# A change to a kernel

A Trainium2 kernel in raw Bass. Each change is traced through the code before it is run; then its result is given, and at the end why.

## The inputs

From the reference program:

~~~python
D_MODEL = 1024
BATCH = 1
SEQ = 512
DEPTH = 1
CTX_LEN = 256
GRID_W = 64
D_MIX = D_MODEL
HEAD_DIM = 64
FT_GROUPS = 4
FT_GDIM = 64
FT_CH = FT_GROUPS * FT_GDIM
ATT_HQ = 8
ATT_HKV = 2
ATT_GROUP = ATT_HQ // ATT_HKV
ATT_CH = ATT_HQ * HEAD_DIM
DN_HEADS = 4
DN_DIM = 64
DN_CH = DN_HEADS * DN_DIM
CONV_K = 3
CONV_CH = 3 * DN_CH
CHUNK = 64
QBLK = 128
D_FF = 4 * D_MODEL
ROPE_THETA = 10000.0
AXIS_DIM = HEAD_DIM // 2
ROT_PAIRS = AXIS_DIM // 2
EPS = 1e-6
_S_F = FT_CH
_S_AQ = _S_F + ATT_CH
_S_AK = _S_AQ + ATT_HKV * HEAD_DIM
_S_AV = _S_AK + ATT_HKV * HEAD_DIM
_S_DQKV = _S_AV + CONV_CH
_S_DZ = _S_DQKV + DN_CH
PROJ = _S_DZ + 4 * DN_HEADS
SPLITS = (_S_F, _S_AQ, _S_AK, _S_AV, _S_DQKV, _S_DZ)
DEPTH_2 = 2
N_HEADS = 8
ATTN_WIDTH = N_HEADS * HEAD_DIM
CONV_CH_2 = 512
CONV_K_2 = 31
D_FF_2 = 2816
D_PLE = 256
Q_BLOCK = 128
FFN_RES = 0.5
Q0 = 0
K0 = Q0 + ATTN_WIDTH
V0 = K0 + ATTN_WIDTH
F0 = V0 + ATTN_WIDTH
C0 = F0 + N_HEADS
GA0 = C0 + 2 * CONV_CH_2
GC0 = GA0 + D_MODEL
def setup_inputs(seed=0):
    out = dict(first_inputs(seed))
    for name, value in second_inputs(seed + 1).items():
        if name != "x":
            out[name + "_2"] = value
    return out
def setup_inputs(seed=0):
    import zlib
    import numpy as np
    out = dict(_drawn_inputs(seed))
    spreads = {}
    factors = {'ctx': 4.828,
     'norm1_g': 8.0,
     'norm2_g': 5.708,
     'q_norm_g': 8.0,
     'k_norm_g': 8.0,
     'a_log': 3.214,
     'o_norm_g': 22.813,
     'conv_b_2': 33.328,
     'g_ff2_2': 9.245,
     'g_ple_2': 43.48,
     'g_ff1_2': 8.0,
     'g_mix_2': 8.0,
     'b_f_2': 8.0,
     'g_conv_2': 8.0}
    for name, (base, spread) in spreads.items():
        noise = np.random.default_rng([zlib.crc32(name.encode()), seed]).standard_normal(out[name].shape)
        drawn = base * np.exp(spread * noise) if base else spread * noise
        out[name] = jnp.asarray(drawn.astype(out[name].dtype))
    for name, factor in factors.items():
        out[name] = (out[name] * factor).astype(out[name].dtype)
    return out
~~~

## The kernel

This version passes the check below. Parts that the changes do not touch are left out, as marked.

~~~python
from contextlib import ExitStack
import numpy as np
import concourse.bass as bass
import concourse.mybir as mybir
F32 = mybir.dt.float32
F32R = mybir.dt.float32r
BF16 = mybir.dt.bfloat16
ALU = mybir.AluOpType
AF = mybir.ActivationFunctionType
AX = mybir.AxisListType.X
KB = 1024
EPS = 1e-6
NEG = -1e30
class Bound:
    def activation(self, *a, **k):
        return lambda eng: eng.activation(*a, **k)
    def dma_start(self, *a, **k):
        return lambda eng: eng.dma_start(*a, **k)
    def matmul(self, *a, **k):
        return lambda eng: eng.matmul(*a, **k)
    def memset(self, *a, **k):
        return lambda eng: eng.memset(*a, **k)
    def reciprocal(self, *a, **k):
        return lambda eng: eng.reciprocal(*a, **k)
    def scalar_tensor_tensor(self, *a, **k):
        return lambda eng: eng.scalar_tensor_tensor(*a, **k)
    def tensor_copy(self, *a, **k):
        return lambda eng: eng.tensor_copy(*a, **k)
    def tensor_reduce(self, *a, **k):
        return lambda eng: eng.tensor_reduce(*a, **k)
    def tensor_scalar(self, *a, **k):
        return lambda eng: eng.tensor_scalar(*a, **k)
    def tensor_tensor(self, *a, **k):
        return lambda eng: eng.tensor_tensor(*a, **k)
    def tensor_tensor_scan(self, *a, **k):
        return lambda eng: eng.tensor_tensor_scan(*a, **k)
    def transpose(self, *a, **k):
        return lambda eng: eng.transpose(*a, **k)
BOUND = Bound()
class Queue:
    def __init__(self, sem, chain):
        self.sem, self.chain, self.n, self.ops = sem, chain, 0, []
    def __call__(self, fn, *marks, sig=True):
        marks = [m for m in marks if m is not None]
        if self.chain and self.n:
            marks.append((self.sem, self.n))
        self.ops.append((marks, fn(BOUND), (self.sem, 1) if sig else None))
        if sig:
            self.n += 1
        return (self.sem, self.n)
    def dma(self, fn, sem, *marks):
        self.ops.append(([m for m in marks if m is not None], fn(BOUND), (sem, 16)))
    def emit(self, eng):
        seen = {}
        for marks, fn, sig in self.ops:
            need = {}
            for s, v in marks:
                if seen.get(id(s), (s, 0))[1] < v:
                    need[id(s)] = (s, max(v, need.get(id(s), (s, 0))[1]))
            for k, (s, v) in need.items():
                eng.wait_ge(s, v)
# ... lines 62 to 65 left out
class Slots:
    def __init__(self, n):
        self.n, self.at, self.free, self.held = n, 0, [[] for _ in range(n)], set()
    def take(self):
        i = next(k % self.n for k in range(self.at, self.at + self.n) if k % self.n not in self.held)
        self.at = i + 1
        self.held.add(i)
        m, self.free[i] = self.free[i], []
        return i, m
    def give(self, i, *marks):
        self.held.discard(i)
        self.free[i] += marks
VCOLS = {}
_at = 0
# ... lines 80 to 82 left out
    VCOLS[_n] = (_at, _w)
    _at += _w
NV = _at
def build(nc, D, out):
    ctx = ExitStack()
    Z0 = 16512
    def sb(name, shape, dt, kb):
        off = Z0 + int(kb * KB)
        assert off % 32 == 0
        return nc.alloc_sbuf_tensor_at(name, shape, dt, offset=off)
    def sem(name):
        return ctx.enter_context(nc.semaphore(name))
    PE, DVE, ACT, POOL = (Queue(sem(n), n != "s_pe") for n in ("s_pe", "s_dve", "s_act", "s_pool"))
    SP = Queue(None, False)
    PS = ctx.enter_context(nc.psum_tensor("PS", [128, 8, 512], F32))
    XT = sb("XT", [128, 8, 512], F32, 0)
    HS = sb("HS", [128, 8, 2, 512], F32R, 16)
    RAW = sb("RAW", [128, 4, 1024], F32, 48)
    SPL = sb("SPL", [128, 4, 2, 1024], F32R, 64)
    ident = sb("ident", [128, 128], F32, 192)
    ones = sb("ones", [128, 128], F32, 192.5)
    onesbd = sb("onesbd", [128, 128], F32, 193)
    idb = sb("idb", [128, 128], BF16, 193.5)
    causal = sb("causal", [128, 128], BF16, 193.75)
    madd = sb("madd", [128, 2, 128], BF16, 194)
    TMP = sb("TMP", [128, 3, 512], F32, 194.5)
    ACC = sb("ACC", [128, 512], F32, 200.5)
    R = sb("R", [128, 512], F32, 202.5)
    VEC = sb("VEC", [128, NV], F32, 204.5)
    MOD = sb("MOD", [128, 48, 2], F32, 205.875)
    COL = sb("COL", [128, 5, 48], F32, 206.375)
    def vec(name, j=0, n=1):
        a = VCOLS[name][0] + j
        return VEC[:, a:a + n]
    def load(dst, src, name, *marks):
        s = sem(name)
        SP.dma(lambda e: e.dma_start(dst, src), s, *marks)
        return (s, 16)
    banks = [[] for _ in range(8)]
    held_banks = set()
    turn = [0, 0]
    def at_bank(*bs):
        m = []
        for b in bs:
            assert b not in held_banks
            held_banks.add(b)
            m += banks[b]
            banks[b] = []
        return m
    def pair():
        k = next(k for k in range(turn[0], turn[0] + 4)
                 if not {2 * (k % 4), 2 * (k % 4) + 1} & held_banks)
        turn[0] = k + 1
        b = 2 * (k % 4)
        return b, at_bank(b, b + 1)
    def single():
        k = next(k for k in range(turn[1], turn[1] + 8) if k % 8 not in held_banks)
        turn[1] = k + 1
        return k % 8, at_bank(k % 8)
    def free_bank(b, *marks):
        held_banks.discard(b)
        banks[b] += marks
    tmp = Slots(3)
    plan = []
    ld = [sem(f"s_ld{i}") for i in range(4)]
    raw_free = [[] for _ in range(4)]
    spl_free = [[] for _ in range(4)]
    loaded, parts = [], []
    used = [0]
    def issue_load():
        i = len(loaded)
        src, nk, ncol = plan[i]
        s = i % 4
        dst = RAW[:, s, 0:nk * ncol]
        SP.dma(lambda e: e.dma_start(dst, src), ld[s], *raw_free[s])
        loaded.append((ld[s], 16 * (i // 4 + 1)))
    def issue_split():
# ... lines 160 to 165 left out
        m1 = ACT(lambda e: e.activation(hi, raw, AF.Copy), loaded[i], *spl_free[s])
        m2 = (POOL if i in on_pool else DVE)(lambda e: e.tensor_tensor(lo, raw, hi, ALU.subtract), m1, *spl_free[s])
# ... lines 168 to 171 left out
    def piece(src):
        i = used[0]
        assert plan[i][0] is src, (i, plan[i][1:])
        used[0] += 1
        while len(parts) < min(i + 4, len(plan)):
            issue_split()
        return i % 4, parts[i]
    def ff(j, n):
        return [(j + a, min(4, n - a)) for a in range(0, n, 4)]
    pieces_of = {}
    on_pool = set()
    def plan_pieces(key, src, nk, k0=0):
        out_ = []
        for a in range(0, nk, 4):
            b = min(4, nk - a)
            p = (src[:, k0 + a:k0 + a + b, :], b, 256)
            if key[0] == "mod" and key[1] >= 8:
                on_pool.add(len(plan))
            plan.append(p)
            out_.append(p)
        pieces_of[key] = out_
    def plan_one(key, src, nk, ncol):
        p = (src, nk, ncol)
        plan.append(p)
        pieces_of[key] = [p]
    W = D
    MODORD = list(range(8, 24))
# ... lines 199 to 215 left out
    def plan_ff(l, w1, w2):
        for a, b in C2:
            for j in range(a, b):
                plan_pieces((w1, l, j), W[w1][l, j], 8)
                plan_pieces((w1, l, 11 + j), W[w1][l, 11 + j], 8)
            for j in range(4):
                plan_pieces((w2, l, a, j), W[w2][l, j], 2 * (b - a), 2 * a)
# ... lines 223 to 240 left out
    PASSES = ((0, 0), (0, 1), (1, 0))
# ... lines 242 to 244 left out
    def tick(n=1):
        due, soon[:] = soon[:], []
        for fn in due:
            fn()
        for _ in range(n):
            for q in (behind, aside):
                if q and next(q[0], None) is None:
                    q.pop(0)
    def catch_up():
        while behind or aside or soon:
            tick()
    def products(key, uses, ncol=256):
# ... lines 257 to 260 left out
        for pi, p in enumerate(ps):
# ... lines 262 to 265 left out
            for u, (rhs, rmarks, cols, bks, bmarks) in enumerate(uses):
                for b in range(nb):
                    o = PS[0:min(128, ncol), bks[b], cols[0]:cols[1]] if ncol >= 128 else PS[0:ncol, bks[b], cols[0]:cols[1]]
                    for k in range(nk):
                        for x, y in PASSES:
                            st = first and k == 0 and (x, y) == (0, 0)
                            sp = final and k == nk - 1 and (x, y) == (1, 0)
                            l_ = w[x][:, k, b * 128:b * 128 + 128] if ncol >= 128 else w[x][:, k, 0:ncol]
                            r_ = rhs(k0 + k, y)
                            sig = (k == nk - 1 and (x, y) == (1, 0))
                            marks = [mark] if (u == 0 and b == 0 and k == 0 and (x, y) == (0, 0)) else []
                            if b == 0 and (x, y) == (0, 0) and rmarks:
                                marks.append(rmarks[k0 + k])
                            if st:
                                marks += bmarks
                            m = PE(lambda e, o=o, l_=l_, r_=r_, st=st, sp=sp: e.matmul(o, l_, r_, start=st, stop=sp),
                                   *marks, sig=sig)
                    if final:
                        done[u][b] = m
# ... lines 285 to 288 left out
    def hs_rhs(T, n=512, c0=0):
        return lambda k, y: T[:, k, y, c0:c0 + n]
    def dense(key, rhs, rmarks, evac, ncol=256, banks_at=None):
        if banks_at is None:
            b, bm = pair() if ncol == 256 else single()
        else:
            b, bm = banks_at, at_bank(banks_at, banks_at + 1)
        d = products(key, [(rhs, rmarks, (0, 512), (b, b + 1), bm)], ncol)[0]
        for i in range(2 if ncol == 256 else 1):
            r = evac(i, PS[:, b + i, :] if ncol == 256 else PS[0:ncol, b + i, :], d[i])
            if r is not None:
                free_bank(b + i, *r)
        return d[-1] if ncol == 256 else d[0]
    def split_act(T, j, src, mark, wmarks=(), n=512, scale=1.0):
        m = ACT(lambda e: e.activation(T[:, j, 0, 0:n], src, AF.Copy), mark, *wmarks)
        return DVE(lambda e: e.tensor_tensor(T[:, j, 1, 0:n], src, T[:, j, 0, 0:n], ALU.subtract), m)
    def rsqrt_rows(dst, src, mark, scale):
        m = DVE(lambda e: e.tensor_scalar(dst, src, scale, EPS, ALU.mult, ALU.add), mark)
        m = ACT(lambda e: e.activation(dst, dst, AF.Sqrt), m)
        return DVE(lambda e: e.reciprocal(dst, dst), m)
    stat = {"acc": None}
    def stats_add(j, src, mark, acc=ACC, n=512):
        s, fm = tmp.take()
        t = TMP[:, s, 0:n]
        m = ACT(lambda e: e.activation(t, src, AF.Square), mark, *fm)
        if j == 0:
            m = DVE(lambda e: e.tensor_copy(acc[:, 0:n], t), m, stat["acc"])
        else:
            m = DVE(lambda e: e.tensor_tensor(acc[:, 0:n], acc[:, 0:n], t, ALU.add), m)
        tmp.give(s, m)
        return m
    def stats_end(mark, dst=R, acc=ACC, n=512, width=1024):
        b, bm = single()
        o = PS[:, b, 0:n]
        m = PE(lambda e: e.matmul(o, ones[:, :], acc[:, 0:n], start=True, stop=True), mark, *bm)
        stat["acc"] = m
        m = rsqrt_rows(dst[:, 0:n], o, m, 1.0 / width)
        free_bank(b, m)
        return m
    def prep(j, gname, T, mark, wmarks):
        m = ACT(lambda e: e.activation(T[:, j, 0, :], XT[:, j, :], AF.Copy, scale=vec(gname, j)), mark, *wmarks)
        m = DVE(lambda e: e.scalar_tensor_tensor(out=T[:, j, 1, :], in0=XT[:, j, :], scalar=vec(gname, j),
                                                 in1=T[:, j, 0, :], op0=ALU.mult, op1=ALU.subtract), m)
        return m, stats_add(j, XT[:, j, :], mark)
    C4 = sb("C4", [128, 8, 4], F32R, 207.375)
    CSI = sb("CSI", [128, 8, 2], F32, 207.5)
    SEL = sb("SEL", [4, 2], F32, 207.625)
    XC = sb("XC", [128, 8, 256], F32, 112)
    HC = sb("HC", [128, 8, 2, 256], F32R, 96)
# ... lines 338 to 348 left out
    m = ACT(lambda e: e.activation(C4[:, :, 0:2], CSI[:, :, :], AF.Copy), m)
    m_c4 = DVE(lambda e: e.tensor_tensor(C4[:, :, 2:4], CSI[:, :, :], C4[:, :, 0:2], ALU.subtract), m)
    m_sel = DVE(lambda e: e.tensor_tensor(SEL[:, :], ident[0:4, 0:2], ident[0:4, 2:4], ALU.add), m_id)
    mod_mark = {}
    def mod(j):
# ... lines 354 to 356 left out
        for p in pieces_of[("mod", j)]:
            slot, (mark, hi, lo) = piece(p[0])
            for k in range(p[1]):
                for x, w in enumerate((hi, lo)):
                    st, sp = k0 + k == 0 and x == 0, k0 + k == 7 and x == 1
                    done = PE(lambda e: e.matmul(PS[0:4, b, 0:256], C4[:, k0 + k, :], w[:, k, :], start=st, stop=sp),
                              mark, m_c4, *(bm if st else []), sig=(k == p[1] - 1 and x == 1))
            spl_free[slot] = [done]
            k0 += p[1]
# ... lines 366 to 369 left out
        def columns():
            for i in range(2):
                m2 = PE(lambda e: e.matmul(PS[:, b, 2 * i:2 * i + 2], row[:, 128 * i:128 * i + 128], SEL[:, :],
                                           start=True, stop=True), m, m_sel)
            tmp.give(s, m2)
            m3 = DVE(lambda e: e.tensor_tensor(MOD[:, 2 * j:2 * j + 2, :], PS[:, b, 0:4].rearrange("p (a c) -> p a c", c=2),
                                               vec("bmod", 2 * j, 2).unsqueeze(2).to_broadcast([128, 2, 2]), ALU.add), m2, m_vec)
            free_bank(b, m3)
            mod_mark[j] = m3
        soon.append(columns)
    RC = sb("RC", [128, 256], F32, 120)
    ACC2 = sb("ACC2", [128, 256], F32, 121)
    SCG = sb("SCG", [128, 8, 2], F32, 122)
# ... lines 383 to 398 left out
    m_sc = DVE(lambda e: e.tensor_tensor(SCG[:, :, :], SCG[:, :, :],
                                         vec("n1", 0, 8).unsqueeze(2).to_broadcast([128, 8, 2]), ALU.mult), m)
    def modulate(T, rows, rr, n, *marks):
        done, late = [], None
        for j, (x, gain, shift) in enumerate(rows):
# ... lines 404 to 408 left out
            def second(j=j, t=t, shift=shift, m=m, s=s):
                m2 = DVE(lambda e: e.scalar_tensor_tensor(out=T[:, j, 1, 0:n], in0=t, scalar=shift,
                                                          in1=T[:, j, 0, 0:n], op0=ALU.add, op1=ALU.subtract), m)
                tmp.give(s, m2)
                done.append(m2)
# ... lines 414 to 420 left out
    BR = sb("BR", [16, 768], F32, 185)
    TRI = sb("TRI", [128, 2, 128], F32, 184)
# ... lines 423 to 426 left out
    m1 = DVE(lambda e: e.tensor_copy(BR[:, 512:768], PS[0:16, b, 0:256]), d[0][0])
    m2 = DVE(lambda e: e.tensor_copy(BR[:, 0:512], PS[0:16, b + 1, :]), d[1][0])
    free_bank(b, m1)
    free_bank(b + 1, m2)
    CT = sb("CT", [128, 5, 48], F32, 191)
# ... lines 432 to 434 left out
    G = {}
# ... lines 436 to 479 left out
        G.update(gc=m_gc, col=m_col, bneg=m_bneg, beta=m_beta)
    aside.append(gate_columns(m1, m2))
    XD = sb("XD", [128, 6, 772], F32, 112)
    KBD = sb("KBD", [128, 2, 12, 128], F32, 153)
    QBD = sb("QBD", [128, 2, 8, 128], F32, 165)
    KTK = sb("KTK", [128, 2, 12, 128], F32, 173)
    VST = sb("VST", [128, 2, 12, 64], F32, 185)
    FT = sb("FT", [128, 2, 512], F32, 131)
    AQ = sb("AQ", [128, 4, 512], F32, 135)
    KT = sb("KT", [128, 768], F32, 143)
    VT = sb("VT", [128, 768], F32, 146)
    DZ = sb("DZ", [128, 2, 512], F32, 149)
# ... lines 492 to 496 left out
        POOL(lambda e, tv=tv: e.memset(tv[0:64, :, 64:128], 0.0))
        m_zero = POOL(lambda e, tv=tv: e.memset(tv[64:128, :, 0:64], 0.0))
    def both_dense(j, evac):
        b, bm = pair()
        b2, bm2 = pair()
        d = products(("in", j), [(hs_rhs(HC, 256), hc_marks, (0, 256), (b2, b2 + 1), bm2),
                                 (hs_rhs(HS), hx_marks, (0, 512), (b, b + 1), bm)])
        for i in range(2):
            m1 = evac(i, PS[:, b2 + i, 0:256], d[0][i], True)
            m2 = evac(i, PS[:, b + i, :], d[1][i], False)
            free_bank(b2 + i, m1)
            free_bank(b + i, m2)
    CV = sb("CV", [128, 770], F32, 200.5)
    VB = sb("VB", [128, 12, 128], F32, 112)
    xd_marks = [[None, None] for _ in range(6)]
    cv_free = [hx_marks[-1], m_r, m_rc]
    def evac_xd(blk):
        def ev(i, ps, m, is_ctx):
            o = XD[:, blk + i, 515:771] if is_ctx else XD[:, blk + i, 1:513]
            r = ACT(lambda e: e.activation(o, ps, AF.Copy), m, hx_marks[-1], hc_marks[-1])
            xd_marks[blk + i][0 if is_ctx else 1] = r
            return [r] if False else r
        return ev
# ... lines 520 to 607 left out
    CS = sb("CS", [128, 2, 512], F32, 102)
    RT = sb("RT", [128, 3, 128], F32, 106)
# ... lines 610 to 645 left out
    def turn_values(mark):
        b, bm = pair()
        for t in range(6):
            m = PE(lambda e: e.transpose(PS[:, b + t // 4, 128 * (t % 4):128 * (t % 4) + 128],
                                         VT[:, 128 * t:128 * t + 128], ident[:, :]), mark, *bm)
        yield 1
        src = PS[:, b:b + 2, :].rearrange("p a n -> p (a n)")[:, 0:768]
        m = ACT(lambda e: e.activation(VT[:, :], src, AF.Copy), m)
        free_bank(b, m)
        free_bank(b + 1, m)
        qk_done["v"] = m
# ... lines 657 to 664 left out
    def evac_kv(i, ps, m, is_ctx):
        T = (KT, VT)[i]
        o = T[:, 512:768] if is_ctx else T[:, 0:512]
        kv_marks.append(ACT(lambda e: e.activation(o, ps, AF.Copy), m))
        return kv_marks[-1]
# ... lines 670 to 679 left out
    def evac_to(T, blk, key):
        def ev(i, ps, m):
            func = AF.Silu if key == "z" else AF.Copy
            r = ACT(lambda e: e.activation(T[:, blk + i, :], ps, func), m)
            out_marks[(key, blk + i)] = r
            if key == "q":
                aside.append(head_norm(T[:, blk + i, :], 512, "qn", 0.125, r, ("q", blk + i)))
            return [r]
        return ev
# ... lines 689 to 694 left out
    PQK = sb("PQK", [128, 2, 2, 8, 128], F32, 16)
    YF = sb("YF", [128, 2, 2, 12, 128], F32, 96)
    OO = sb("OO", [128, 2, 8, 64], F32, 32)
    MSK = sb("MSK", [128, 2, 6, 128], BF16, 128)
    SETS = [[sb(f"st{a}{i}", [128, 4, 128], F32, base + 2 * i) for i in range(4)]
# ... lines 700 to 702 left out
    def bc_col(col, n=128):
        return col.unsqueeze(2).to_broadcast([128, col.shape[1], n])
    def bc_mat(mat, n=4):
        return mat.unsqueeze(1).to_broadcast([128, n, 128])
# ... lines 707 to 709 left out
    def inverse(a, dd, hp, q):
        E_, LT, T_, P_ = SETS[a]
        cs = slice(24 * dd + 12 * hp + 4 * q, 24 * dd + 12 * hp + 4 * q + 4)
        Y = YF[:, dd, hp, 4 * q:4 * q + 4, :]
        flat = lambda t: t.rearrange("p c n -> p (c n)")
        m = DVE(lambda e: e.tensor_tensor(P_[:, :, :], bc_mat(ident[:, :]), bc_col(gc[:, cs]), ALU.mult),
                *phase, *set_free[a])
# ... lines 717 to 721 left out
        b1, bm = single()
        PE(lambda e: e.matmul(PS[:, b1, :], onesbd[:, :], flat(P_[:, :, :]), start=True, stop=False), m, *bm)
        m = PE(lambda e: e.matmul(PS[:, b1, :], idb[:, :], bc_mat(madd[:, dd, :]), start=False, stop=True), *m_bf)
        b3, bm = single()
        for c in range(4):
            k = KBD[:, hp, 4 * q + c, :]
            m3 = PE(lambda e, c=c, k=k: e.matmul(PS[:, b3, 128 * c:128 * c + 128], k, k, start=True, stop=True),
                    bd_marks[("k", hp)], *bm)
        yield 1
        m = DVE(lambda e: e.tensor_tensor(E_[:, :, :], PS[:, b1, :].rearrange("p (c n) -> p c n", n=128),
                                          bc_col(gc[:, cs]), ALU.subtract), m)
        free_bank(b1, m)
        m_e = ACT(lambda e: e.activation(E_[:, :, :], E_[:, :, :], AF.Exp), m)
        m = DVE(lambda e: e.tensor_tensor(P_[:, :, :], bc_mat(ident[:, :]), bc_col(beta[:, cs]), ALU.mult), m, m_beta)
        yield 1
        b2, bm = single()
        m2 = PE(lambda e: e.matmul(PS[:, b2, :], onesbd[:, :], flat(P_[:, :, :]), start=True, stop=True), m, *bm)
        if q < 2:
            b4, bm = single()
            for c in range(4):
                m4 = PE(lambda e, c=c: e.matmul(PS[:, b4, 128 * c:128 * c + 128], KBD[:, hp, 4 * q + c, :],
                                                QBD[:, hp, 4 * q + c, :], start=True, stop=True),
                        bd_marks[("q", hp)], *bm)
        yield 1
        m = DVE(lambda e: e.tensor_tensor(flat(LT[:, :, :]), flat(E_[:, :, :]), PS[:, b3, :], ALU.mult), m_e, m3)
        free_bank(b3, m)
        m = DVE(lambda e: e.tensor_tensor(flat(LT[:, :, :]), flat(LT[:, :, :]), PS[:, b2, :], ALU.mult), m2)
        free_bank(b2, m)
        if q < 2:
            o = PQK[:, dd, hp, 4 * q:4 * q + 4, :]
            mq = DVE(lambda e: e.tensor_tensor(flat(o), flat(E_[:, :, :]), PS[:, b4, :], ALU.mult), m4)
            free_bank(b4, mq)
            pq_marks[(dd, hp, q)] = mq
            m = mq
        starting.pop()
        def level(lv, mark):
            return POOL(lambda e: e.tensor_tensor(E_[:, :, :], LT[:, :, :], bc_mat(MSK[:, dd, lv, :]), ALU.mult), mark)
        m1 = POOL(lambda e: e.tensor_tensor(T_[:, :, :], LT[:, :, :], bc_mat(MSK[:, dd, 0, :]), ALU.mult), m, m_msk)
        my = DVE(lambda e: e.tensor_tensor(Y, bc_mat(ident[:, :]), T_[:, :, :], ALU.subtract), m1)
        ml = level(1, m)
        yield 1
        b1, bm = single()
        for c in range(4):
            m = PE(lambda e, c=c: e.transpose(PS[:, b1, 128 * c:128 * c + 128], Y[:, c, :], ident[:, :]), my, *bm)
        mt = ACT(lambda e: e.activation(flat(T_[:, :, :]), PS[:, b1, :], AF.Copy), m)
        free_bank(b1, mt)
        yield 1
        for lv in range(1, 6):
            b1, bm = single()
            for c in range(4):
                m = PE(lambda e, c=c, b1=b1: e.matmul(PS[:, b1, 128 * c:128 * c + 128], E_[:, c, :], T_[:, c, :],
                                                      start=True, stop=True), ml, mt, *bm)
            if lv < 5:
                ml = level(lv + 1, m)
            mp = ACT(lambda e, b1=b1: e.activation(flat(P_[:, :, :]), PS[:, b1, :], AF.Copy), m)
            free_bank(b1, mp)
            yield 1
            while len(held_banks) > 6:
                yield 1
            b2, bm = single()
            for c in range(4):
                m = PE(lambda e, c=c, b2=b2: e.matmul(PS[:, b2, 128 * c:128 * c + 128], P_[:, c, :], Y[:, c, :],
                                                      start=True, stop=True), mp, my, *bm)
            if lv < 5:
                b3, bm = single()
                for c in range(4):
                    m3 = PE(lambda e, c=c, b3=b3: e.matmul(PS[:, b3, 128 * c:128 * c + 128], Y[:, c, :], P_[:, c, :],
                                                           start=True, stop=True), *bm)
                mt = DVE(lambda e, b3=b3: e.tensor_tensor(flat(T_[:, :, :]), flat(T_[:, :, :]), PS[:, b3, :],
                                                          ALU.subtract), m3)
                free_bank(b3, mt)
                m = m3
            my = DVE(lambda e, b2=b2: e.tensor_tensor(flat(Y), flat(Y), PS[:, b2, :], ALU.subtract), m)
            free_bank(b2, my)
            yield 1
        set_free[a] = [my]
        y_marks[(dd, hp, q)] = my
    def alternate(streams):
        live = [s for s in streams]
        while live:
            live = [s for s in live if next(s, None) is not None]
    def chained(a, jobs):
        for j in jobs:
            yield from inverse(a, *j)
    SC = [[sb(f"sc{i}{k}", [128, 64], F32, 44 + i + 0.25 * k) for k in range(4)] for i in range(4)]
    VN = [sb(f"vn{i}", [128, 64], F32, 202.5 + 0.25 * i) for i in range(4)]
    m_o = DVE(lambda e: e.memset(OO[:, :, :, :], 0.0), *phase)
    o_marks = []
    def scan(i, dd, hp):
        S, VBc, RR, VE = SC[i]
        V2 = VN[i]
        ms = DVE(lambda e: e.memset(S[:, :], 0.0), *phase)
        order = [8, 9, 10, 11] + list(range(8)) if dd == 0 else [11, 10, 9, 8] + list(range(7, -1, -1))
        def beta_v(c, *marks):
            x = 24 * dd + 12 * hp + c
            return POOL(lambda e: e.tensor_scalar(VBc[:, :], VST[:, hp, c, :], beta[:, x:x + 1], None, ALU.mult), *marks)
        mv = beta_v(order[0], m_beta, bd_marks[("v", hp)], *phase)
        yield 1
        for n, c in enumerate(order):
            while (dd, hp, c // 4) not in y_marks:
                yield 1
            x = 24 * dd + 12 * hp + c
            latent = c < 8
            ym = y_marks[(dd, hp, c // 4)]
            b, bm = single()
            mk = PE(lambda e: e.matmul(PS[:, b, 0:64], KBD[:, hp, c, :], S[:, :], start=True, stop=True), ms, *bm)
            if latent:
                mk = PE(lambda e: e.matmul(PS[:, b, 64:128], QBD[:, hp, c, :], S[:, :], start=True, stop=True))
            mr = mfree = DVE(lambda e: e.scalar_tensor_tensor(out=RR[:, :], in0=PS[:, b, 0:64], scalar=bneg[:, x:x + 1],
                                                              in1=VBc[:, :], op0=ALU.mult, op1=ALU.add), mk, mv, m_bneg)
            if latent:
                o = OO[:, hp, c, :]
                mfree = DVE(lambda e: e.scalar_tensor_tensor(out=o, in0=PS[:, b, 64:128], scalar=egc[:, x:x + 1],
                                                             in1=o, op0=ALU.mult, op1=ALU.add), m_o)
            free_bank(b, mfree)
            if n < 11:
                mv = beta_v(order[n + 1], mr)
            yield 1
            b, bm = single()
            m = PE(lambda e: e.matmul(PS[:, b, 0:64], YF[:, dd, hp, c, :], RR[:, :], start=True, stop=True), mr, ym, *bm)
            mve = DVE(lambda e: e.tensor_scalar(VE[:, :], PS[:, b, 0:64], ed[:, x:x + 1], None, ALU.mult), m, m_col)
            if latent:
                mve = DVE(lambda e: e.tensor_copy(V2[:, :], PS[:, b, 0:64]), m)
            free_bank(b, mve)
            yield 1
            b, bm = single()
            m = PE(lambda e: e.matmul(PS[:, b, 0:64], KTK[:, hp, c, :], VE[:, :], start=True, stop=True), mve,
                   bd_marks[("t", hp)], *bm)
            if latent:
                m = PE(lambda e: e.matmul(PS[:, b, 64:128], PQK[:, dd, hp, c, :], V2[:, :], start=True, stop=True))
            ms = mo = DVE(lambda e: e.scalar_tensor_tensor(out=S[:, :], in0=S[:, :], scalar=etot[:, x:x + 1],
                                                           in1=PS[:, b, 0:64], op0=ALU.mult, op1=ALU.add), m)
            if latent:
                mo = DVE(lambda e: e.tensor_tensor(o, o, PS[:, b, 64:128], ALU.add))
                o_marks.append(mo)
            free_bank(b, mo)
            yield 1
    jobs = [(dd, hp, q) for n in range(3) for dd, q in ((0, (2, 0, 1)[n]), (1, (2, 1, 0)[n])) for hp in range(2)]
    alternate([chained(a, jobs[a::3]) for a in range(3)] + [scan(i, i // 2, i % 2) for i in range(4)])
    OD = sb("OD", [128, 2, 8, 2, 64], F32, 16)
    SQ = sb("SQ", [128, 16, 64], F32, 179)
    RO = sb("RO", [128, 16], F32, 183)
    gdn_end = [o_marks[-1], o_marks[-2], o_marks[-3], o_marks[-4]]
    dn_marks = []
    def delta_output():
        of = OO[:, :, :, :].rearrange("p a c n -> p (a c) n")
        m = DVE(lambda e: e.tensor_tensor(SQ[:, :, :], of, of, ALU.mult), *gdn_end)
        m = DVE(lambda e: e.tensor_reduce(RO[:, :], SQ[:, :, :], AX, ALU.add), m)
# ... lines 870 to 876 left out
        for t in range(2):
            m = DVE(lambda e, t=t: e.tensor_tensor(odf[:, :, t, :], of,
                                                   vec("on", 0, 64).unsqueeze(1).to_broadcast([128, 16, 64]), ALU.mult), m)
            yield 1
        for hp in range(2):
            for q in range(2):
                b, bm = single()
                for c in range(4):
                    mm = PE(lambda e, c=c: e.transpose(
                        PS[:, b, 128 * c:128 * c + 128], OD[:, hp, 4 * q + c, :, :].rearrange("p t n -> p (t n)"),
                        ident[:, :]), m, *bm)
                for h in range(2):
                    s_ = slice(64 * h, 64 * h + 64)
                    a = PS[s_, b, :].rearrange("p (c n) -> p c n", n=128)[:, :, 64 * h:64 * h + 64]
                    z = DZ[s_, hp, 256 * q:256 * q + 256].rearrange("p (c n) -> p c n", n=64)
                    mz = DVE(lambda e, a=a, z=z: e.tensor_tensor(z, z, a, ALU.mult), mm)
                free_bank(b, mz)
                yield 1
            dn_marks.append(split_act(HS, 6 + hp, DZ[:, hp, :], mz, gdn_end))
            yield 1
    behind.append(delta_output())
    PT = sb("PT", [128, 2, 6, 512], F32, 153)
    KD = sb("KD", [128, 2, 768], F32, 96)
    VK = VT[:, :].rearrange("p (t n) -> p t n", n=128)
    PB = sb("PB", [128, 4, 768], F32, 102)
    RT2 = sb("RT2", [128, 3, 128], F32, 177)
    SM = sb("SM", [128, 2, 6], F32, 178.5)
    DFT = sb("DFT", [128, 2, 4, 512], F32, 115)
    DFD = sb("DFD", [128, 256], F32, 185)
    GF = sb("GF", [128, 4, 2, 2, 128], F32, 96)
# ... lines 907 to 930 left out
        def over_sum():
            m2 = DVE(lambda e: e.reciprocal(sm, sm), m)
            p_marks[u] = DVE(lambda e: e.tensor_scalar(p, p, sm, None, ALU.mult), m2)
        scale_rows()
        unscaled.append(over_sum)
    def scale_rows():
        while unscaled:
            unscaled.pop()()
# ... lines 939 to 946 left out
    def att_scores(u):
        h, qb = units[u]
        r = slice(64 * (h % 2), 64 * (h % 2) + 64)
        g = h // 4
        b = 2 * (u % 2)
        bm = at_bank(b, b + 1)
        q = AQ[r, h // 2, 128 * qb:128 * qb + 128]
        PE(lambda e: e.matmul(PS[:, b, :], q, KD[r, g, 0:512], start=True, stop=True), aq_marks[h // 2], m_kd, *bm)
        m = PE(lambda e: e.matmul(PS[:, b + 1, 0:256], q, KD[r, g, 512:768], start=True, stop=True))
        w, pb_free[u % 4] = pb_free[u % 4], []
        softmax_rows(u, b, 768, PB[:, u % 4, :], m, w)
# ... lines 958 to 984 left out
        m1 = split_act(HS, 2 + j, PS[:, bk, :], m, dn_marks + gdn_end)
# ... lines 986 to 1022 left out
    def residual(j, ps, m, gain):
        g = gain
        x_marks[j] = DVE(lambda e: e.scalar_tensor_tensor(out=XT[:, j, :], in0=ps, scalar=g, in1=XT[:, j, :],
                                                          op0=ALU.mult, op1=ALU.add), m, x_marks[j])
        return x_marks[j]
    sts = [None]
    def ev_out(jp):
        def ev(i, ps, m):
            j = 2 * jp + i
            r = residual(j, ps, m, MOD[:, 16 + j, 0:1])
            sts[0] = stats_add(j, XT[:, j, :], r)
            return [r]
        return ev
# ... lines 1036 to 1043 left out
    FF = sb("FF", [128, 12, 2, 512], F32R, 96)
    HS2 = sb("HS2", [128, 8, 2, 512], F32R, 160)
    SA = sb("SA", [128, 4, 512], F32, 144)
# ... lines 1047 to 1049 left out
    def part(T, j, src, mark, wmarks):
        return split_act(T, j, src, mark, wmarks)
    def ev_relu(a, jp):
        def ev(i, ps, m):
            s, fm = tmp.take()
            t = TMP[:, s, :]
            m = DVE(lambda e: e.tensor_scalar(t, ps, 0.0, None, ALU.max), m, *fm)
            m2 = ACT(lambda e: e.activation(t, t, AF.Square), m)
            k = 2 * (jp - a) + i
            ff_marks[k] = part(FF, k, t, m2, ff_free)
            tmp.give(s, ff_marks[k])
            return [m]
        return ev
    def ev_ff_out(jp, last, gain, nxt_, T, hfree):
        def ev(i, ps, m):
            j = 2 * jp + i
            r = residual(j, ps, m, gain(j))
            if last:
                nx_marks[j], sts[0] = prep(j, nxt_, T, r, hfree) if nxt_ else (r, stats_add(j, XT[:, j, :], r))
            return [r]
        return ev
# ... lines 1071 to 1079 left out
    AS = sb("AS", [128, 4, 2, 512], F32R, 96)
    CP = sb("CP", [128, 4, 2, 512], F32R, 112)
    MS = sb("MS", [128, 8, 2, 512], F32R, 128)
    QQ = sb("QQ", [128, 4, 512], F32, 128)
    KK = sb("KK", [128, 4, 512], F32, 136)
    VV = sb("VV", [128, 4, 512], F32, 144)
    CA = sb("CA", [128, 4, 512], F32, 152)
    AP_ = sb("AP_", [128, 4, 542], F32, 160)
# ... lines 1088 to 1090 left out
    CW = sb("CW", [128, 132], F32, 191)
    SEL2 = sb("SEL2", [16, 18], F32, 191.625)
    CL = sb("CL", [16, 512], F32, 112)
    RH = sb("RH", [16, 2, 512], F32, 114)
    PTMP = sb("PTMP", [128, 512], F32, 118)
    RCV = sb("RCV", [128, 512], F32, 128)
    MG = sb("MG", [128, 4, 512], F32, 160)
    SM2 = sb("SM2", [128, 2, 6], F32, 191.75)
    PP = sb("PP", [128, 2, 2, 512], F32R, 96)
    PR = sb("PR", [128, 2, 512], F32, 104)
    def times_r(dst, ps, m, scale=None, *marks):
        if scale is None:
            return DVE(lambda e: e.tensor_tensor(dst, ps, R[0:dst.shape[0], :], ALU.mult), m, m_r, *marks)
        return DVE(lambda e: e.scalar_tensor_tensor(out=dst, in0=ps, scalar=scale, in1=R[:, :], op0=ALU.mult,
                                                    op1=ALU.mult), m, m_r, *marks)
    def swiglu(l, w1, w2, T, marks, nxt_, Tn, ff_wait, n_wait):
        nonlocal m_r
# ... lines 1108 to 1110 left out
        for ci, (a, bnd) in enumerate(C2):
            for j in range(a, bnd):
                sa = {}
                def ev_a(i, ps, m, j=j):
                    t = SA[:, 2 * (j % 2) + i, :]
                    m1 = times_r(t, ps, m, None, *sa_free)
                    sa[i] = ACT(lambda e: e.activation(t, t, AF.Silu), m1)
                    return [m1]
                def ev_b(i, ps, m, j=j):
                    s, fm = tmp.take()
                    t = TMP[:, s, :]
                    m1 = times_r(t, ps, m, None, *fm)
                    m2 = DVE(lambda e: e.tensor_tensor(t, t, SA[:, 2 * (j % 2) + i, :], ALU.mult), sa[i])
                    k = 2 * (j - a) + i
                    ff_marks[k] = part(FF, k, t, m2, free)
                    tmp.give(s, ff_marks[k])
                    return [m1]
                dense((w1, l, j), hs_rhs(T), marks, ev_a)
                last_in = dense((w1, l, 11 + j), hs_rhs(T), marks, ev_b)
            for j in range(4):
                last = dense((w2, l, a, j), hs_rhs(FF), list(ff_marks),
                             ev_ff_out(j, ci == 1, lambda q: 0.5, nxt_, Tn, n_wait + [last_in]))
            free = [last]
        m_r = stats_end(sts[0])
        return last
    last = None
    for l in range(2):
# ... lines 1138 to 1142 left out
        m_s2 = load(SEL2[:, :], D["c_sel"], f"s_s2{l}", last)
        m_pd = POOL(lambda e: e.memset(AP_[:, :, 0:30], 0.0), last)
        ap_marks = [None] * 4
        def ev_ga(blk):
            def ev(i, ps, m):
                ap_marks[blk + i] = times_r(AP_[:, blk + i, 30:542], ps, m, None, *z)
                return [ap_marks[blk + i]]
            return ev
        def ev_gb(blk):
            def ev(i, ps, m):
                s, fm = tmp.take()
                t = TMP[:, s, :]
                m1 = times_r(t, ps, m, None, *fm)
                m2 = ACT(lambda e: e.activation(t, t, AF.Sigmoid), m1)
                o = AP_[:, blk + i, 30:542]
                m3 = DVE(lambda e: e.tensor_tensor(o, o, t, ALU.mult), m2, ap_marks[blk + i])
                tmp.give(s, m3)
                ap_marks[blk + i] = m3
                return [m1]
            return ev
        ca_marks = [None] * 4
        def conv31(blk):
            acc = CA[:, blk, :]
            w = lambda k: CW[:, 31 * blk + k:31 * blk + k + 1]
            m = DVE(lambda e: e.tensor_scalar(acc, AP_[:, blk, 0:512], w(0), CW[:, 124 + blk:125 + blk],
                                              ALU.mult, ALU.add), ap_marks[blk], m_pd, m_cw)
            yield 1
            for k in range(1, 31):
                m = DVE(lambda e, k=k: e.scalar_tensor_tensor(out=acc, in0=AP_[:, blk, k:k + 512], scalar=w(k), in1=acc,
                                                              op0=ALU.mult, op1=ALU.add), m)
                ca_marks[blk] = m
                yield 1
        def conv31_pool(blk):
            acc = CA[:, blk, :]
            w = lambda k: CW[:, 31 * blk + k:31 * blk + k + 1]
            m = POOL(lambda e: e.tensor_scalar(acc, AP_[:, blk, 0:512], w(0), CW[:, 124 + blk:125 + blk],
                                               ALU.mult, ALU.add), ap_marks[blk], m_pd, m_cw)
            for k in range(1, 31):
                m = POOL(lambda e, k=k: e.tensor_scalar(PTMP[:, :], AP_[:, blk, k:k + 512], w(k), None, ALU.mult))
                m = POOL(lambda e: e.tensor_tensor(acc, acc, PTMP[:, :], ALU.add))
            ca_marks[blk] = m
        for j in range(2):
# ... lines 1185 to 1210 left out
        def ev_qk(T, blk, scale, key):
            def ev(i, ps, m):
                qk_marks[(key, blk + i)] = times_r(T[:, blk + i, :], ps, m, scale, *z)
                return [qk_marks[(key, blk + i)]]
            return ev
# ... lines 1216 to 1220 left out
                def turned():
                    b, bm = single()
                    for q in range(4):
                        m2 = PE(lambda e, q=q: e.transpose(PS[:, b, 128 * q:128 * q + 128], t[:, 128 * q:128 * q + 128],
                                                           ident[:, :]), m1, *bm)
                    tmp.give(s, m2)
                    o = VV[:, :, 128 * (blk + i):128 * (blk + i) + 128]
                    m3 = ACT(lambda e: e.activation(o, PS[:, b, :].rearrange("p (c n) -> p c n", n=128), AF.Copy),
                             m2, *z)
                    free_bank(b, m3)
                    v_mark.append(m3)
# ... lines 1232 to 1324 left out
        def hold(key):
            def ev(i, ps, m):
                held[(key, i)] = (ps, m)
                return None
            return ev
        def ev_gate(key, j, hb):
            def ev(i, ps, m):
                t = MG[:, 2 * key + i, :]
                m1 = times_r(t, ps, m, None, *cp_marks)
                m2 = ACT(lambda e: e.activation(t, t, AF.Sigmoid), m1)
                y, my = held[(key, i)]
                m3 = DVE(lambda e: e.tensor_tensor(t, t, y, ALU.mult), m2, my)
                free_bank(hb + i, m3)
                if key == 1:
                    m3 = DVE(lambda e: e.tensor_tensor(t, t, MG[:, i, :], ALU.add), m3)
                    ms_marks[2 * j + i] = split_act(MS, 2 * j + i, t, m3, cp_marks)
                return [m1]
# ... lines 1342 to 1359 left out
        def ev_pg(i, ps, m):
            t = SA[:, i, :]
            m1 = times_r(t, ps, m, None, last)
            held[(2, i)] = ACT(lambda e: e.activation(t, t, AF.Sigmoid), m1)
            return [m1]
        def ev_pp(j2):
            def ev(i, ps, m):
                j = 2 * j2 + i
                t = SA[:, i, :]
                m1 = DVE(lambda e: e.tensor_tensor(t, t, ps, ALU.mult), m, held[(2, i)])
                r = DVE(lambda e: e.tensor_tensor(XT[:, j, :], XT[:, j, :], t, ALU.add), m1)
                x_marks[j] = r
                if nxt_name:
                    nx_marks[j], sts[0] = prep(j, nxt_name, HS2, r, [last])
                else:
                    sts[0] = stats_add(j, XT[:, j, :], r)
                return [m1]
# ... lines 1377 to 1388 left out
        SP.dma(lambda e, j=j: e.dma_start(ov[:, j, :], XT[:, j, :]), s_out, m)
# ... lines 1390 to 1392 left out
        def _(eng):
            SP.emit(eng)
            eng.wait_ge(s_out, 16 * 8)
        @block.tensor
        def _(eng):
            PE.emit(eng)
        @block.vector
        def _(eng):
            DVE.emit(eng)
        @block.scalar
        def _(eng):
            ACT.emit(eng)
        @block.gpsimd
        def _(eng):
            POOL.emit(eng)
# ... lines 1408 to 1454 left out
def kernel(**inputs):
# ... lines 1456 to 1459 left out
    def pieces(w):
        k, n = w.shape
        return np.ascontiguousarray(w.reshape(k // 128, 128, n // 256, 256).transpose(2, 1, 0, 3))
    def rows(w):
        return np.ascontiguousarray(w.reshape(w.shape[0] // 128, 128, -1).transpose(1, 0, 2))
    def col(v):
        return v.reshape(-1, 128).T
    w_in = x["w_in"][0]
    two = lambda fn, name: np.stack([fn(x[name][l]) for l in range(2)])
    A = dict(constants())
# ... lines 1470 to 1488 left out
    def gate_cols(v):
        v = v.reshape(2, 2, 2)
        return np.broadcast_to(v.transpose(2, 0, 1)[:, None, :, :, None], (2, 64, 2, 2, 12)).reshape(128, 48)
    V = {"n1": col(x["norm1_g"][0]), "n2": col(x["norm2_g"][0]), "bmod": col(x["b_mod"][0]),
         "cw": x["conv_w"][0].reshape(3, 6, 128).transpose(2, 0, 1).reshape(128, 18),
         "qn": np.tile(x["q_norm_g"][0], 2)[:, None], "kn": np.tile(x["k_norm_g"][0], 2)[:, None], "c": cc,
         "dt": gate_cols(x["dt_bias"][0]), "alog": gate_cols(x["a_log"][0]),
         "on": np.broadcast_to(x["o_norm_g"][0], (128, 64)), "fin": col(x["g_final_2"])}
    for l in range(2):
        V[f"ff1_{l}"], V[f"mix_{l}"] = col(x["g_ff1_2"][l]), col(x["g_mix_2"][l])
        V[f"ff2_{l}"], V[f"ple_{l}"] = col(x["g_ff2_2"][l]), col(x["g_ple_2"][l])
        V[f"bf_{l}"] = np.tile(x["b_f_2"][l], 16)[:, None]
# ... lines 1501 to 1503 left out
    for name, a in A.items():
        a = np.ascontiguousarray(a)
        arrays["in_" + name] = a
        D[name] = nc.dram_tensor("in_" + name, a.shape, mybir.dt.from_np(a.dtype), kind="ExternalInput").ap()
    out = nc.dram_tensor("out_0", (1024, 512), F32, kind="ExternalOutput").ap()
# ... lines 1509 to 1512 left out
~~~

## The check

Each version is built for the chip and then run in the instruction-level simulator with its race detector on. The run must end, and the outputs must be finite and agree with the reference within bounds. A version can fail by a data race, a semaphore race, a deadlock, NaN or inf, wrong values, a read of memory that it has not written, or a refusal by the build. The simulator fills memory that was never written with NaN and refuses most reads of bytes that still belong to an earlier tile.

## Change 1, to the kernel above

~~~diff
--- before.py
+++ after.py
@@ -42,8 +42,8 @@
         self.sem, self.chain, self.n, self.ops = sem, chain, 0, []
     def __call__(self, fn, *marks, sig=True):
         marks = [m for m in marks if m is not None]
-        if self.chain and self.n:
-            marks.append((self.sem, self.n))
+        if self.chain and self.n >= self.chain:
+            marks.append((self.sem, self.n + 1 - self.chain))
         self.ops.append((marks, fn(BOUND), (self.sem, 1) if sig else None))
         if sig:
             self.n += 1
@@ -92,8 +92,9 @@
         return nc.alloc_sbuf_tensor_at(name, shape, dt, offset=off)
     def sem(name):
         return ctx.enter_context(nc.semaphore(name))
-    PE, DVE, ACT, POOL = (Queue(sem(n), n != "s_pe") for n in ("s_pe", "s_dve", "s_act", "s_pool"))
-    SP = Queue(None, False)
+    PE, DVE, ACT, POOL = (Queue(sem(n), c) for n, c in (("s_pe", 0), ("s_dve", 2), ("s_act", 2),
+                                                          ("s_pool", 1)))
+    SP = Queue(None, 0)
     PS = ctx.enter_context(nc.psum_tensor("PS", [128, 8, 512], F32))
     XT = sb("XT", [128, 8, 512], F32, 0)
     HS = sb("HS", [128, 8, 2, 512], F32R, 16)
@@ -314,8 +315,9 @@
         if j == 0:
             m = DVE(lambda e: e.tensor_copy(acc[:, 0:n], t), m, stat["acc"])
         else:
-            m = DVE(lambda e: e.tensor_tensor(acc[:, 0:n], acc[:, 0:n], t, ALU.add), m)
+            m = DVE(lambda e: e.tensor_tensor(acc[:, 0:n], acc[:, 0:n], t, ALU.add), m, stat["sum"])
         tmp.give(s, m)
+        stat["sum"] = m
         return m
     def stats_end(mark, dst=R, acc=ACC, n=512, width=1024):
         b, bm = single()
@@ -743,9 +745,9 @@
                                                 QBD[:, hp, 4 * q + c, :], start=True, stop=True),
                         bd_marks[("q", hp)], *bm)
         yield 1
-        m = DVE(lambda e: e.tensor_tensor(flat(LT[:, :, :]), flat(E_[:, :, :]), PS[:, b3, :], ALU.mult), m_e, m3)
+        m = m_lt = DVE(lambda e: e.tensor_tensor(flat(LT[:, :, :]), flat(E_[:, :, :]), PS[:, b3, :], ALU.mult), m_e, m3)
         free_bank(b3, m)
-        m = DVE(lambda e: e.tensor_tensor(flat(LT[:, :, :]), flat(LT[:, :, :]), PS[:, b2, :], ALU.mult), m2)
+        m = DVE(lambda e: e.tensor_tensor(flat(LT[:, :, :]), flat(LT[:, :, :]), PS[:, b2, :], ALU.mult), m2, m_lt)
         free_bank(b2, m)
         if q < 2:
             o = PQK[:, dd, hp, 4 * q:4 * q + 4, :]
@@ -791,7 +793,7 @@
                                                           ALU.subtract), m3)
                 free_bank(b3, mt)
                 m = m3
-            my = DVE(lambda e, b2=b2: e.tensor_tensor(flat(Y), flat(Y), PS[:, b2, :], ALU.subtract), m)
+            my = DVE(lambda e, b2=b2: e.tensor_tensor(flat(Y), flat(Y), PS[:, b2, :], ALU.subtract), m, my)
             free_bank(b2, my)
             yield 1
         set_free[a] = [my]
@@ -806,7 +808,7 @@
     SC = [[sb(f"sc{i}{k}", [128, 64], F32, 44 + i + 0.25 * k) for k in range(4)] for i in range(4)]
     VN = [sb(f"vn{i}", [128, 64], F32, 202.5 + 0.25 * i) for i in range(4)]
     m_o = DVE(lambda e: e.memset(OO[:, :, :, :], 0.0), *phase)
-    o_marks = []
+    o_marks, o_last = [], {}
     def scan(i, dd, hp):
         S, VBc, RR, VE = SC[i]
         V2 = VN[i]
@@ -832,7 +834,7 @@
             if latent:
                 o = OO[:, hp, c, :]
                 mfree = DVE(lambda e: e.scalar_tensor_tensor(out=o, in0=PS[:, b, 64:128], scalar=egc[:, x:x + 1],
-                                                             in1=o, op0=ALU.mult, op1=ALU.add), m_o)
+                                                             in1=o, op0=ALU.mult, op1=ALU.add), o_last.get((hp, c), m_o))
             free_bank(b, mfree)
             if n < 11:
                 mv = beta_v(order[n + 1], mr)
@@ -854,6 +856,7 @@
             if latent:
                 mo = DVE(lambda e: e.tensor_tensor(o, o, PS[:, b, 64:128], ALU.add))
                 o_marks.append(mo)
+                o_last[(hp, c)] = mo
             free_bank(b, mo)
             yield 1
     jobs = [(dd, hp, q) for n in range(3) for dd, q in ((0, (2, 0, 1)[n]), (1, (2, 1, 0)[n])) for hp in range(2)]
@@ -1120,7 +1123,7 @@
                     s, fm = tmp.take()
                     t = TMP[:, s, :]
                     m1 = times_r(t, ps, m, None, *fm)
-                    m2 = DVE(lambda e: e.tensor_tensor(t, t, SA[:, 2 * (j % 2) + i, :], ALU.mult), sa[i])
+                    m2 = DVE(lambda e: e.tensor_tensor(t, t, SA[:, 2 * (j % 2) + i, :], ALU.mult), sa[i], m1)
                     k = 2 * (j - a) + i
                     ff_marks[k] = part(FF, k, t, m2, free)
                     tmp.give(s, ff_marks[k])
~~~

### Trace

1. The hunks in order.
 - `Queue.__call__`: the own-semaphore wait goes from `self.n` to `self.n + 1 - self.chain`, once `self.n >= self.chain`.
 - Queue creation: s_pe gets 0, s_dve 2, s_act 2, s_pool 1, SP 0.
 - `stats_add`: the accumulating add on ACC/ACC2 also takes `stat["sum"]`, which every call then records.
 - `inverse`: the second LT product takes `m_lt`; the Y subtraction takes the old `my`.
 - `scan`: new dict `o_last`, keyed (hp, c), is used by the egc update of OO and written after the last add.
 - `swiglu` `ev_b`: the TMP × SA product also takes `m1`.
 - No buffer, bank or shape changes.

2. Arithmetic of the queue. POOL has chain 1: at n = 1 it waits for 1, at n = 50 for 50, as before. PE and SP have 0 and add nothing, as before. DVE and ACT have chain 2: the first and second operations have no self wait, the third (n = 2) waits for 1, and the 101st (n = 100) waits for 99. Operation k therefore waits for k-2. Only the directly preceding operation may be unfinished, so exposure is limited to adjacent DVE/DVE or ACT/ACT pairs without a mark. The Trainium skill's VectorE page warns that a same-engine read-after-write with no semaphore reads stale data, so such a pair matters.

3. Do counts stay unambiguous with two operations in flight? Increments of s_dve come only from DVE operations, likewise s_act. The Trainium skill's TensorE page calls ACT and DVE strict FIFO, so value v is reached by the v-th operation. A mark `(s_dve, v)` covers all v operations, including the one before a returned mark. `free_bank(b, mve)` in `scan` therefore covers both the VE and the V2 read. No wait value exceeds the issued count, so no new cycle of waits exists.

4. `stats_add`. j = 0 copies into acc and sets `stat["sum"]`; j = 1 waits for it; j = 7 waits for j = 6's add. Could the key be missing? The printed callers start at j = 0, which takes the other branch and stores it. If ACC and ACC2 streams mix, the stored count is the later one and covers the earlier. The j = 0 copy against the prior matmul read is covered by `stat["acc"]` where that is set. `stats_end` waits for the last mark, and `rsqrt_rows` links its three operations explicitly.

5. Helpers. In `split_act` DVE waits for its ACT. In `prep` the second half waits for ACT, and the Square reads XT under `mark`; two adjacent ACT reads of XT do not conflict. In `residual` the DVE waits for `x_marks[j]`. `m_c4` waits for ACT, and `m_sel` reads ident under `m_id`. The two BR copies touch columns 512:768 and 0:512, disjoint. In `issue_split` the lo subtraction waits for m1.

6. `inverse`, first part. E_ subtraction (DVE) waits for PE; Exp waits for that; P_ with beta waits for the subtraction. Is P_ overwritten while matmul b1 reads it? The subtraction waited for the later PE mark, and PE completes in order. LT first product waits `m_e, m3`; the second now waits m_lt, which closes a truly adjacent read-after-write. mq reads E_ only and writes PQK. POOL then waits for mq, whose count includes both LT products.

7. `inverse`, levels. lv = 1: PE reads E_ and T_; ACT writes P_ after m; PE reads P_ and Y under mp and my; DVE updates T_ after m3, then Y after m3. These adjacent DVE operations use T_/b3 and Y/b2, which are disjoint. lv = 3: T_ was last written by DVE, and the b1 matmuls waited on that mt, so the order travels through PE. lv = 5: there is no b3, m is the b2 matmul, and the old `my` is evaluated before reassignment. `set_free[a] = [my]` starts the next job.

8. `scan`, a latent chunk, by queue position. DVE issues mr at 1, mfree at 2, VE at 3, V2 at 4, ms at 5, mo at 6 when undisturbed; other streams only widen gaps. mfree reads PS columns 64:128 with no PE mark of its own, yet mr directly before it waited for the second matmul, and the queue has passed that wait. It does not read RR. V2 similarly follows VE's wait on m and writes another buffer. ms reads S, last written a whole chunk earlier; the first time the memset is tied through mk. mo has no mark, but its self wait at 6 covers 4, thus mfree at 2.

9. Can two directions of `scan` collide on OO[:, hp, c]? If mfree of direction 0 is followed at once by direction 1's pair, the order is mfree0, mr1, mfree1: distance 2, covered. mfree0, ms1, mo1 is also distance 2, as are mo0, ms1, mo1 and mo0, mr1, mfree1. `o_last` adds an explicit wait when the other direction has already finished; otherwise `m_o` orders the zeroing. A non-latent c = 8..11 step never touches OO. S, RR, VE and V2 are private to each i, with PE reads closed by the mk or m waits.

10. After the scan. SQ waits for the four last o_marks; the reduce waits for SQ. The two OD products chain through m. The mz pair uses partitions 0:64 and 64:128 of DZ, no overlap, and `split_act` waits for the later count. `over_sum` passes m2 from reciprocal to the product. Lines inside `delta_output` and `softmax_rows` are left out.

11. The two later layers. `ev_a`: product, then Silu on m1. `ev_b`: times_r writes t, and the next DVE product reads t; `sa[i]` names only ACT, and the added `m1` closes it. `part` waits for m2. `ev_gb` goes DVE, ACT, DVE by marks. `conv31` passes m through all 31 taps; `conv31_pool` passes no marks but POOL keeps chain 1. `ev_gate`: m3 then the add takes m3; MG[:, i] from key 0 is at least two positions back. `ev_pp`: r waits for m1. `ev_relu` alternates engines with marks.

12. Overwrites across adjacent operations. SA in `ev_pg` is rewritten after r, followed by at least the stats add, so the self wait covers r. TMP slots return with the last reader's mark. R is rewritten in `rsqrt_rows` after a PE matmul that depends on later DVE adds.

13. The unseen bodies (conv3, head_norm, gate_columns, softmax_rows, f_scores, f_values, att_values, final output) may hold an adjacent unmarked pair; the printed lines do not show one, and no guess is made.

14. Weighing: every printed adjacent dependence has a mark or distance two. The riskiest access is the unmarked `mo` add into OO, closed by `marks.append((self.sem, self.n + 1 - self.chain))` with ms always between. Forecast: the version should pass, the residual risk being a data race in an unprinted body.

Verdict before the run: it passes the check (chance of passing: 77 in 100).

### Result

The version passed the check.

## Why change 1 passed

A near version failed with a data race:

~~~text
RaceCondition: Single-core race (core 0)
READ(ACC_60) without proper synchronization with prior op WRITE(ACC_60) which is DVE instruction #17, but this READ is only synchronized with DVE instructions through #16.
Prior Instruction I-16612 : DVE TensorCopy wait:S[s_dve]>=15 out=[dt.float32@ACC_60_set:[[512, 128], [1, 512]]] in=[dt.float32@TMP_59_set:[[1536, 128], [1, 512]]]  update:S[s_dve]++1
Current Instruction I-16615 : DVE TensorTensor wait:S[s_dve]>=16 out=[dt.float32@ACC_60_set:[[512, 128], [1, 512]]] in=[dt.float32@ACC_60_set:[[512, 128], [1, 512]], dt.float32@TMP_59_set+512:[[1536, 128], [1, 512]]] op=AluOpType.add  update:S[s_dve]++1
~~~

From that version to this one (the hunks that bear on the fault; 6 others are left out):

~~~diff
--- before.py
+++ after.py
@@ -43,6 +43,6 @@
     def __call__(self, fn, *marks, sig=True):
         marks = [m for m in marks if m is not None]
-        if self.chain and self.n > 1:
-            marks.append((self.sem, self.n - 1))
+        if self.chain and self.n >= self.chain:
+            marks.append((self.sem, self.n + 1 - self.chain))
         self.ops.append((marks, fn(BOUND), (self.sem, 1) if sig else None))
         if sig:
@@ -93,6 +93,7 @@
     def sem(name):
         return ctx.enter_context(nc.semaphore(name))
-    PE, DVE, ACT, POOL = (Queue(sem(n), n != "s_pe") for n in ("s_pe", "s_dve", "s_act", "s_pool"))
-    SP = Queue(None, False)
+    PE, DVE, ACT, POOL = (Queue(sem(n), c) for n, c in (("s_pe", 0), ("s_dve", 2), ("s_act", 2),
+                                                          ("s_pool", 1)))
+    SP = Queue(None, 0)
     PS = ctx.enter_context(nc.psum_tensor("PS", [128, 8, 512], F32))
     XT = sb("XT", [128, 8, 512], F32, 0)
@@ -315,6 +316,7 @@
             m = DVE(lambda e: e.tensor_copy(acc[:, 0:n], t), m, stat["acc"])
         else:
-            m = DVE(lambda e: e.tensor_tensor(acc[:, 0:n], acc[:, 0:n], t, ALU.add), m)
+            m = DVE(lambda e: e.tensor_tensor(acc[:, 0:n], acc[:, 0:n], t, ALU.add), m, stat["sum"])
         tmp.give(s, m)
+        stat["sum"] = m
         return m
     def stats_end(mark, dst=R, acc=ACC, n=512, width=1024):
~~~

The version passes because an operation on DVE or ACT now waits for the one two places back, through `marks.append((self.sem, self.n + 1 - self.chain))`, and the adjacent dependent pairs that this wait leaves open have marks of their own. Any dependence on the operation directly before it then needs a mark of its own.

The running sum in `stats_add` is where the near version broke. The copy at j = 0 and the add at j = 1 can be neighbours on DVE, and the add's other mark names only the ACT Square. The near version already made DVE wait two back: with n = 17 the add waited for 16, while the TensorCopy that wrote ACC was instruction #17. The message says exactly that: the READ is "only synchronized with DVE instructions through #16". Here `stat["sum"]` holds 17 for that pair, so the add waits for 17.

The full chain, `marks.append((self.sem, self.n))`, protected the same lines in the kernel before the change.

The queue lines also differ for POOL. The near version gave it the two-back wait. This one gives it chain 1, which orders the tap pairs in `conv31_pool` that write and then read `PTMP` with no marks. That fault in the near version was not run.

The deciding rule, that a same-engine read on DVE, with no explicit drain between, needs a wait covering its writer, comes from the message. The VectorE page of the Trainium skill agrees.

On a chip. No chip run of this version is shown, and a pass in the simulator leaves that open.

The trace in hindsight. The forecast was right. Steps 2 and 4 decided it: the wait reaches only k-2, and the accumulator add names its predecessor. Recounting gives 1 for the third operation, 99 for the 101st and 50 for POOL at n = 50, as written.

Step 11 is false in "`conv31_pool` passes no marks": its first operation passes `ap_marks[blk], m_pd, m_cw`, and only the 60 after it pass none. Its conclusion stands through chain 1. Step 11 also says that `ev_relu` alternates engines: its Square and the Copy in `split_act` are two ACT operations in succession, and the mark `m2` orders them. Step 6 is wrong that `mq` reads `E_` only, since it also reads `PS[:, b4, :]`, and for q = 2 there is no `mq`, so POOL waits for the second LT product; neither changes its conclusion.

Step 3 drew completion order from a FIFO queue, more than the cited words say. Step 13 rested on left-out bodies; the pass settles, for the checker, that they hold no pair it reports. The trace named no second fault.

To carry over. When a queue's wait on its own semaphore is loosened from the last operation to the one before it, list each adjacent pair on that engine that shares bytes and of which at least one writes them, and find a mark on the second that covers the first. Keep the full chain on a DVE, ACT or POOL queue where an operation with no marks depends on the one directly before it, as in `conv31_pool`.
